# A change to a kernel

A Trainium2 kernel in raw Bass. Each change is traced through the code before it is run; then its result is given, and at the end why.

## The inputs

From the reference program:

~~~python
D_MODEL = 1024
BATCH = 1
SEQ = 256
DEPTH = 2
CHUNK = 64
Q_BLOCK = 128
RMS_EPS = 1e-6
LN_EPS = 1e-5
ROPE_THETA = 500000.0
ROPE_FRACTION = 4
DIFF_HEADS = D_MODEL // 256
DIFF_HEAD_DIM = 64
DIFF_WIDTH = DIFF_HEADS * 2 * DIFF_HEAD_DIM
CONV_CHANNELS = D_MODEL - DIFF_WIDTH
CONV_WIDTH = 31
SSM_CHANNELS = D_MODEL // 4
SSM_GROUP = 16
SSM_GROUPS = SSM_CHANNELS // SSM_GROUP
SSM_STATE = 64
DT_MIN = 1e-3
DT_MAX = 1e-1
MLA_V_DIM = 128
MLA_HEADS = (D_MODEL - SSM_CHANNELS) // MLA_V_DIM
MLA_NOPE_DIM = 128
MLA_ROPE_DIM = 64
MLA_Q_RANK = D_MODEL // 4
MLA_KV_RANK = D_MODEL // 8
MLA_ROPE_THETA = 10000.0
D_FF = -(-8 * D_MODEL // (3 * 256)) * 256
EVEN_IN = 3 * DIFF_WIDTH + 2 * CONV_CHANNELS
ODD_IN = SSM_CHANNELS + MLA_Q_RANK + MLA_KV_RANK + MLA_ROPE_DIM
GRID_W = 64
CTX_LEN = 256
HEAD_DIM = 64
NA_HEADS = 8
NA_WIN_H = 8
NA_WIN_W = 16
GQA_Q_HEADS = 8
GQA_KV_HEADS = 2
GQA_REP = GQA_Q_HEADS // GQA_KV_HEADS
NA_WIDTH = NA_HEADS * HEAD_DIM
EPS = 1e-6
def setup_inputs(seed=0):
    out = dict(first_inputs(seed))
    for name, value in second_inputs(seed + 1).items():
        if name != "x":
            out[name + "_2"] = value
    return out
def setup_inputs(seed=0):
    import zlib
    import numpy as np
    out = dict(_drawn_inputs(seed))
    spreads = {}
    factors = {'l0_mix_post': 2.814,
     'l0_subln': 3.302,
     'l0_conv_ln_g': 3.852,
     'l0_conv_ln_b': 3.678,
     'l0_ffn_pre': 3.1,
     'l0_ffn_post': 4.4,
     'l1_mix_pre': 4.204,
     'l1_mix_post': 5.059,
     'l1_a_re': 8.0,
     'l1_a_im': 2.829,
     'l1_log_dt': 3.027,
     'l1_b_re': 4.218,
     'l1_b_im': 3.778,
     'l1_c_re': 3.853,
     'l1_c_im': 4.103,
     'l1_b_glu': 8.0,
     'l1_q_norm': 8.0,
     'l1_kv_norm': 5.542,
     'l1_ffn_pre': 4.02,
     'l1_ffn_post': 6.093,
     'b_mod_2': 5.56,
     'norm1_2': 8.0,
     'na_rpb_2': 8.0,
     'q_gain_2': 8.0,
     'k_gain_2': 8.0,
     'norm2_2': 5.361,
     'final_norm_2': 2.82}
    for name, (base, spread) in spreads.items():
        noise = np.random.default_rng([zlib.crc32(name.encode()), seed]).standard_normal(out[name].shape)
        drawn = base * np.exp(spread * noise) if base else spread * noise
        out[name] = __import__('jax').numpy.asarray(drawn.astype(out[name].dtype))
    for name, factor in factors.items():
        out[name] = (out[name] * factor).astype(out[name].dtype)
    return out
~~~

## The kernel

This version passes the check below. Parts that the changes do not touch are left out, as marked.

~~~python
from contextlib import ExitStack
import numpy as np
import concourse.bass as bass
from concourse import mybir
F32 = mybir.dt.float32
F32R = mybir.dt.float32r
I32 = mybir.dt.int32
ALU = mybir.AluOpType
ACT = mybir.ActivationFunctionType
AX_X = mybir.AxisListType.X
P = 128
D = 1024
SEQ = 256
TT = SEQ // P
KD = D // P
FF = -(-8 * D // (3 * 256)) * 256
HALF = 1024
RING = 6
LINE = 24
GU_W = 256
FF_STEPS = FF // GU_W
GU_CH = KD * 2 * GU_W // HALF
# ... lines 23 to 34 left out
HD, NAH, GQH, GKV = 64, 8, 8, 2
RPB_R, RPB_C = 15, 31
CTX, XS = 0, 1
# ... lines 38 to 48 left out
    at, out = 0, {}
# ... lines 50 to 57 left out
    p, first = np.arange(P), np.array(WINDOWS)
# ... lines 59 to 69 left out
    strip, half = np.arange(P)[:, None] // 32, np.arange(48)[None, :] // 24
# ... lines 71 to 139 left out
        self.count, self.tiles, self.order, self.first, self.source = 0, {}, [], {}, {}
# ... lines 141 to 143 left out
    def gemm(self, name, w, widths, at=None, pair=None, halves=1, modulated=(), k_groups=None):
# ... lines 145 to 149 left out
        self.first[name] = self.count
        tiles, col, rows = [], 0, w.shape[0] // P
        for n, width in enumerate(widths):
# ... lines 153 to 165 left out
        self.tiles[name] = tiles
# ... lines 167 to 170 left out
        self.first[name] = self.count
# ... lines 172 to 175 left out
        self.first[name] = self.count
# ... lines 177 to 179 left out
        tile, part = divmod(self.mod_taken[l], KD // 2)
# ... lines 181 to 185 left out
    def split(self, end):
        return end - sum(j < end for j in self.whole)
    def end(self, name):
        at = self.order.index(name) + 1
        return self.first[self.order[at]] if at < len(self.order) else self.count
def build(nc, a, out):
    plan = Plan()
# ... lines 193 to 207 left out
    for s, l in ((CTX, 0), (XS, 0), (CTX, 1), (XS, 1)):
# ... lines 209 to 216 left out
        plan.gemm(f"o_{n}", a["w_o_2"][l], [512] * 2)
        f_in = a["w_ffn_in_2"][l]
        plan.ffn(f"ffn_{n}", f_in[:, 0:FF], f_in[:, FF:2 * FF], a["w_ffn_out_2"][l])
# ... lines 220 to 227 stand in the diff
    norm_no = {n: i for i, n in enumerate(NORMS)}
    RES = ["out0", "ffn0", "out1", "ffn1", "o_c0", "ffn_c0", "o_x0", "ffn_x0", "o_x1", "ffn_x1"]
    res_no = {n: i for i, n in enumerate(RES)}
    GATED = RES[4:]
    gate_no = {n: i for i, n in enumerate(GATED)}
    AHEAD = {"mix_c0": "ffn1", "mix_x0": "ffn_c0", "mix_c1": "ffn_x0"}
    EARLY = [*AHEAD, "mix_x1"]
    UNDIVIDED = {"mix0": None, "ffn0": "out0", "mix1": "ffn0", "ffn1": "out1"}
# ... lines 236 to 241 stand in the diff
    late_end = {n: late_base[n] + LATE_MOD[n][2] for n in LATE_MOD}
    FIRST_LOWS = 6
# ... lines 244 to 254 left out
    with ExitStack() as stack:
        def sb(name, shape, dt=F32, st=stack):
            return st.enter_context(nc.sbuf_tensor(name, shape, dt))
        def sem(name):
            return stack.enter_context(nc.semaphore(name))
# ... lines 260 to 263 left out
        mod = sb("mod", [P, 2, 4, 12, 2])
        small = sb("small", [P, 400])
        rdiag = sb("rdiag", [P, TT, P])
# ... lines 267 to 270 left out
        wh = sb("wh", [P, RING, HALF], F32R)
        wl = sb("wl", [P, RING, HALF], F32R)
        X = sb("X", [P, TT, D])
        Y = sb("Y", [P, TT, D])
        xh = sb("xh", [P, KD, SEQ], F32R)
        xl = sb("xl", [P, KD, SEQ], F32R)
        xf = sb("xf", [P, 2, 512])
        gain = sb("gain", [P, D])
# ... lines 279 to 284 left out
        C = extra[:, :].rearrange("p (t d) -> p t d", t=TT)
# ... lines 286 to 370 left out
        bias = view("b2", 2, NAH, 4, 32)
# ... lines 372 to 379 left out
        early = gates[:, 0, :].rearrange("p (t d) -> p t d", t=TT)
# ... lines 381 to 394 left out
        bank = [stack.enter_context(nc.psum_tensor(f"bank{i}", [P, 512], F32)) for i in range(8)]
# ... lines 396 to 400 left out
        gub, gub0 = bank[4:6], bank[0:2]
# ... lines 402 to 411 left out
        ident = C_("ident")
# ... lines 413 to 420 left out
        def words(t):
            return t.bitcast(F32)
# ... lines 423 to 428 left out
        sumsq, std, rstd, sumsq4, spare = scalars(TT), scalars(TT), scalars(TT), scalars(4), scalars(1)
# ... lines 430 to 437 left out
        nscale, csilu = scalars(8), scalars(16)
        dt, mag4, th, th4, th64, kf, cs, fre, fim, t8a, t8b, den = (scalars(8) for _ in range(12))
        ki = scalars(8).bitcast(I32)
        fgain = arena[:, 0:D]
# ... lines 442 to 448 stand in the diff
        tap_set, tap_used, tap_out = sem("tap_set"), sem("tap_used"), sem("tap_out")
        raw_loaded = [sem(f"raw_loaded{i}") for i in range(RING)]
        hi_ready, lo_ready, chunk_used = sem("hi_ready"), sem("lo_ready"), sem("chunk_used")
        const_set = sem("const_set")
        norm_ss, norm_std, norm_xn = sem("norm_ss"), sem("norm_std"), sem("norm_xn")
        norm_tr, norm_col, norm_xt, xt_split = sem("norm_tr"), sem("norm_col"), sem("norm_xt"), sem("xt_split")
        evac, o_rows, res_half = sem("evac"), sem("o_rows"), sem("res_half")
        y_half, res_ss, res_std, res_done = (sem(n) for n in ("y_half", "res_ss", "res_std", "res_done"))
        silu_ready, h_ready, hid_tr, hid_split = sem("silu_ready"), sem("h_ready"), sem("hid_tr"), sem("hid_split")
        dve_step, act_step = sem("dve_step"), sem("act_step")
        c_silu, c_set, disc_a, disc_v, b_bar, b_tr, b_ev = (sem(n) for n in ("c_silu", "c_set", "disc_a", "disc_v", "b_bar", "b_tr", "b_ev"))
        lam_p, lam_e = sem("lam_p"), sem("lam_e")
# ... lines 461 to 475 left out
        scale_set, bias_set, g_sq, g_std, head_scaled, qkv_ready, qt_tr, qt_ev = (
            sem(n) for n in ("scale_set", "bias_set", "g_sq", "g_std", "head_scaled", "qkv_ready", "qt_tr", "qt_ev"))
        gate_sig, m_ready, m_tr, m_ev, gate_mm, gate_set, fin_ss, fin_std, fin, fin_half, fin_root, fin_gain, fin_act, end_done = (
            sem(n) for n in ("gate_sig", "m_ready", "m_tr", "m_ev", "gate_mm", "gate_set", "fin_ss", "fin_std", "fin", "fin_half", "fin_root", "fin_gain", "fin_act", "end_done"))
        def pair_of(name, i):
            if name in ("in_c0", "in_x0", "in_x1") and i >= PRELUDE:
                return bank[4], bank[5]
            if name in ("uq", "ukv"):
                return bank[2 * ((i + (name == "ukv")) % 2)], bank[2 * ((i + (name == "ukv")) % 2) + 1]
            p = 2 * ((plan.first_pair[name] + i) % 3)
            return bank[p], bank[p + 1]
        def turn_banks(name):
# ... lines 488 to 496 left out
            return [b for b in bank[0:6] if b not in pair_of(job, 0)]
        mod_rows = rdiag.rearrange("p t c -> p (t c)")
        def window_rows(g, r):
            at = 64 * (r % 2) + WINDOWS[g]
# ... lines 501 to 509 stand in the diff
            def load_x(half, loaded):
                for t in range(TT):
                    sp.dma_start(X[:, t, half], a["x"][t * P:t * P + P, half]).then_inc(loaded, 16)
# ... lines 513 to 515 left out
            def slot_free(j):
                if j >= RING and j - RING in plan.whole:
                    sp.wait_ge(chunk_used, j - RING + 1)
                elif j >= RING:
                    sp.wait_ge(lo_ready, plan.split(j - RING + 1))
                    if j - RING < FIRST_LOWS:
                        sp.wait_ge(lo_first, j - RING + 1)
            def load(j):
                w, k, rows, col, width = plan.source[j]
                slot_free(j)
                dst = raw[:, j % RING, 0:rows * width].rearrange("p (k n) -> p k n", k=rows)
                src = w[k * P:(k + rows) * P, col:col + width].rearrange("(k p) n -> p k n", p=P)
                if rows > 1:
                    h = rows // 2
                    parts = [(dst[:, 0:h], src[:, 0:h]), (dst[:, h:], src[:, h:])]
                else:
                    h = width // 2
                    parts = [(dst[:, :, 0:h], src[:, :, 0:h]), (dst[:, :, h:], src[:, :, h:])]
# ... lines 534 to 688 left out
        def _(act):
            at = [0]
            def hi_until(end):
                for j in range(at[0], min(end, plan.count)):
                    if j in plan.whole:
                        continue
                    s = j % RING
                    n = size(j) if j in plan.source else HALF
                    first = 0
                    if j == 0:
                        first = n // 2
                        act.wait_ge(first_row_in, 16)
                        nc.scalar.activation(wh[:, s, 0:first], raw[:, s, 0:first], ACT.Copy).then_inc(first_row_hi, 1)
                    act.wait_ge(raw_loaded[s], 32 * (j // RING + 1))
                    if j >= RING:
                        act.wait_ge(chunk_used, j - RING + 1)
                    nc.scalar.activation(wh[:, s, first:n], raw[:, s, first:n], ACT.Copy).then_inc(hi_ready, 1)
                at[0] = max(at[0], end)
# ... lines 707 to 709 left out
            def step(ins):
                steps[0] += 1
                ins.then_inc(act_step, 1)
            def settle():
                act.wait_ge(act_step, steps[0])
# ... lines 715 to 718 left out
            def norm_roots(name, src, ready):
                n = norm_no[name]
                prepare_roots()
                for t in range(TT):
                    ready(t)
                    if TT * n + t:
                        act.wait_ge(norm_ss, TT * n + t)
                    nc.scalar.activation(xf.rearrange("p a b -> p (a b)"), src[:, t, :], ACT.Square,
                                         accum_out=sumsq[:, t:t + 1]).then_inc(norm_ss, 1)
# ... lines 728 to 735 stand in the diff
                    act.wait_ge(res_half, g + t + 1)
                    settle()
# ... lines 738 to 752 stand in the diff
                    act.wait_ge(norm_tr, 4 * early_no[name] + pair + 1)
                    for k in (2 * pair, 2 * pair + 1):
                        src = banks[pair][:, 256 * (k % 2):256 * (k % 2) + 256]
                        nc.scalar.activation(src, src, ACT.Identity, scale=scale(k), bias=shift(k)).then_inc(norm_xt, 1)
            def norm_high(name, gains, pairs):
                for pair in pairs:
                    if pair == 3:
                        act.wait_ge(xt_split, split_at[name] + 2)
                    for k in (2 * pair, 2 * pair + 1):
                        act.wait_ge(norm_col, KD * col_no[name] + k + 1)
                        nc.scalar.activation(xh[:, k, :], column(name, k), ACT.Identity, scale=V_(gains, k), bias=zero)\
                          .then_inc(norm_xt, 1)
# ... lines 765 to 814 left out
            def residual_done(name, t):
                act.wait_ge(res_done, TT * res_no[name] + t + 1)
# ... lines 817 to 1076 left out
            for c in range(SSM_T):
                nc.scalar.activation(yv[:, 256 * c:256 * c + 256], scratch[:, 256 * c:256 * c + 256], ACT.Sigmoid,
                                     bias=V_("b_glu", c)).then_inc(z_sig, 1)
            post_gemm("out1")
            undivided_norm("ffn1", "l1_ffn_pre", 3, plan.first["ffn1"])
            ffn("ffn1", sg1, ahead=lambda: norm_roots("mix_c0", C, lambda t: act.wait_ge(ctx_in, 16)))
# ... lines 1083 to 1096 stand in the diff
                    act.wait_ge(qt_tr, q + 1)
                    nc.scalar.activation(dst, src[:, :].rearrange("p (a b) -> p a b", a=2), ACT.Copy).then_inc(qt_ev, 1)
            def load_bias(l, part):
                table, n = bias.rearrange("p b h d u -> p (b h d u)"), slice(4 * P * part, 4 * P * part + 4 * P)
                act.dma_start(table[:, n], a["rpb"][l, :, n]).then_inc(bias_in, 16)
            def evac_in(name, s):
                n = ("c0", "x0", "c1", "x1").index(name)
                act.wait_ge(g_sq, n + 1)
                nc.scalar.activation(gsd, gsq, ACT.Sqrt, scale=1.0 / HD, bias=eps6).then_inc(g_std, 1)
            def half_block(s, l, ahead=lambda: None):
# ... lines 1107 to 1172 left out
                act.wait_ge(evac, plan.tile_no[f"in_{name}"] + 9)
# ... lines 1174 to 1176 left out
                for pair in range(4):
                    act.wait_ge(m_tr, 4 * n + pair + 1)
                    nc.scalar.activation(xh[:, 2 * pair:2 * pair + 2, :],
# ... lines 1180 to 1187 stand in the diff
                    if name != "x1" else [], ahead)
                tail(f"ffn_{name}")
            half_block(CTX, 0, lambda: norm_roots("mix_x0", X, lambda t: residual_done("ffn1", t)))
            half_block(XS, 0, lambda: norm_roots("mix_c1", C, lambda t: residual_done("ffn_c0", t)))
# ... lines 1192 to 1217 left out
        def _(dve):
            v = nc.vector
            steps = [0]
            def step(ins):
                steps[0] += 1
                ins.then_inc(dve_step, 1)
            def settle(back=0):
                dve.wait_ge(dve_step, steps[0] - back)
            def split(k, n, src, done):
                h = xh[:, k:k + n, :]
                shaped = src.rearrange("p (a b) -> p a b", a=n)
                step(v.tensor_copy(h, shaped))
                settle()
                v.tensor_tensor(xl[:, k:k + n, :], shaped, words(h), ALU.subtract).then_inc(done, 1)
            def norm_rows(name, src):
                n = norm_no[name]
                for t in range(TT):
                    dve.wait_ge(norm_std, TT * n + t + 1)
                    if name in EARLY:
                        step(v.reciprocal(rstd[:, t:t + 1], std[:, t:t + 1]))
                        settle()
# ... lines 1239 to 1271 stand in the diff
            def norm_backs(name):
                n = norm_no[name]
                for t in range(TT):
                    dve.wait_ge(norm_std, TT * n + t + 1)
                    v.reciprocal(back[:, t:t + 1], std[:, t:t + 1]).then_inc(norm_xn, 1)
                dve.wait_ge(norm_xn, TT * n + TT)
            def tile_done(name, i):
                dve.wait_ge(chunk_used, plan.tiles[name][i][2][-1][0] + 1)
            def take(name, i, put):
                tile_done(name, i)
                width = plan.tiles[name][i][1]
# ... lines 1283 to 1285 left out
            def post(name, banks, after_halves=lambda: None):
# ... lines 1287 to 1289 left out
                def product(n, t):
                    dve.wait_ge(res_ss, r + 2 * n + t + 1)
                    v.tensor_tensor(branch(n, t), banks[n][t][:, :], gain[:, 512 * n:512 * n + 512], ALU.mult)\
                     .then_inc(y_half, 1)
                def root(t):
                    dve.wait_ge(res_std, r // 2 + t + 1)
                    step(v.reciprocal(rstd[:, t:t + 1], std[:, t:t + 1]))
                    settle()
# ... lines 1298 to 1540 left out
                def scaled(out, x, factor):
                    step(v.scalar_tensor_tensor(out=out, in0=x, scalar=scale[:, t:t + 1], in1=factor, op0=ALU.mult, op1=ALU.mult))
# ... lines 1543 to 1818 left out
            def norm_scale(s, l, which):
                g = V_(f"norm{1 if which == 1 else 2}_{l}")
                v.scalar_tensor_tensor(out=as24(nscale), in0=mod_cols(l, which, s), scalar=1.0, in1=as24(g),
                                       op0=ALU.add, op1=ALU.mult).then_inc(scale_set, 1)
            def gate_spread(name, dst):
# ... lines 1824 to 1843 stand in the diff
                for t in range(TT):
                    for n in range(2):
# ... lines 1846 to 1849 left out
                    v.tensor_tensor(dst[:, t, 512:], accb[1][t][:, :], dst[:, t, 512:], ALU.add).then_inc(res_done, 1)
            def head_norm(name, s, l, first):
                n = ("c0", "x0", "c1", "x1").index(name)
                heads = GQH + GKV - first
                flat = p2.rearrange("p a b -> p (a b)")
                rows = gst_c1 if name == "c1" else gst
# ... lines 1856 to 1912 left out
            def half_block(s, l, last_addition=lambda: None, ahead=None):
# ... lines 1914 to 2037 left out
                gate_spread(f"o_{name}", gain)
                norm_scale(s, l, 4)
                m_split(2)
                m_split(3)
# ... lines 2042 to 2048 stand in the diff
                else:
                    ffn(f"ffn_{name}", sg2, h2, ahead=ahead)
                return lambda: gated_ffn(f"ffn_{name}", dst)
            ffn("ffn1", sg1, h1, mod_blocks("ffn1"), ahead=lambda: early_norm(CTX, 0))
            rest_of_mod("ffn1")
            add = half_block(CTX, 0, lambda: post("ffn1", accb), lambda: early_norm(XS, 0))
            add = half_block(XS, 0, add, lambda: early_norm(CTX, 1))
# ... lines 2056 to 2067 left out
            def last_root(t):
                dve.wait_ge(fin_std, t + 1)
                v.reciprocal(rstd[:, t:t + 1], std[:, t:t + 1]).then_inc(fin_root, 1)
                dve.wait_ge(fin_root, t + 1)
            def last_rows(t, n):
                half = slice(512 * n, 512 * n + 512)
                v.scalar_tensor_tensor(out=Y[:, t, half], in0=X[:, t, half], scalar=rstd[:, t:t + 1], in1=fgain[:, half], op0=ALU.mult,
                                       op1=ALU.mult).then_inc(fin, 1)
# ... lines 2076 to 2090 left out
        def _(pe):
            mm, tr = nc.tensor.matmul, nc.tensor.transpose
            def chunk_ready(j):
                pe.wait_ge(hi_ready, plan.split(j + 1))
                pe.wait_ge(lo_ready, plan.split(j + 1))
            def product(dst, x_hi, x_lo, w_hi, w_lo, first, last):
                mm(dst, x_hi, w_hi, start=first, stop=False, skip_group_check=True)
                mm(dst, x_lo, w_hi, start=False, stop=False, skip_group_check=True)
                return mm(dst, x_hi, w_lo, start=False, stop=last, skip_group_check=True)
# ... lines 2100 to 2122 left out
            def tile_chunk(name, i, part, shift=0, rows_done=None):
                width, parts = plan.tiles[name][i][1:]
                j, k0, rows = parts[part]
                if j < FIRST_LOWS:
                    first_chunk(name, i, part)
                    return
                chunk_ready(j)
                s = j % RING
                by_row = [(r, t) for t in range(TT) for r in range(rows)]
                by_weight = [(r, t) for r in range(rows) for t in range(TT)]
                for r, t in by_row if rows_done else by_weight:
                    k = k0 + r
                    first, last = part == 0 and r == 0, part == len(parts) - 1 and r == rows - 1
                    w, x = slice(r * width, (r + 1) * width), slice(t * P, t * P + P)
                    ins = product(pair_of(name, i)[t][:, 0:width], xh[:, shift + k, x], xl[:, shift + k, x],
                                  wh[:, s, w], wl[:, s, w], first, last)
# ... lines 2139 to 2144 stand in the diff
                for part, (j, k0, rows) in enumerate(parts):
                    chunk_ready(j)
# ... lines 2147 to 2176 left out
            def keep_pace(n, b):
                for _ in range(n):
                    mm(b[:, 0:P], ones[:, :], ones[:, :], start=True, stop=True, skip_group_check=True)
# ... lines 2180 to 2212 left out
            def turn(b, src, done):
                for i in range(2):
                    for t in range(TT):
                        ins = tr(b[:, 256 * i + P * t:256 * i + P * t + P], src(i, t), ident)
# ... lines 2217 to 2229 stand in the diff
                    if 0 in pairs:
                        pe.wait_ge(x_half, x_half_at[res] + TT)
                    else:
                        pe.wait_ge(res_done, TT * res_no[res] + TT)
                else:
                    pe.wait_ge(norm_xn, TT * n + TT)
                if name not in EARLY:
                    for k in range(2 * pairs[0], 2 * pairs[0] + 4):
                        for t in range(TT):
                            ins = tr(column(name, k)[:, P * t:P * t + P], rows[:, t, k * P:k * P + P], ident)
                        ins.then_inc(norm_col, 1)
                    return
                for pair in pairs:
                    if pair == 3 and AHEAD.get(name) in LATE_MOD:
                        pe.wait_ge(mod_ready, 4 * MOD_TURN[AHEAD[name]] + 4)
# ... lines 2245 to 2252 stand in the diff
                    if step > 1:
                        pe.wait_ge(h_ready, (0 if i is None else i * TT) + TT * (f * FF_STEPS + step))
                    for c in chunks:
                        pe.wait_ge(hi_ready, more + plan.split(j + c + 1))
# ... lines 2257 to 2263 stand in the diff
                                w = slice(k * 512, k * 512 + 512)
                                for t in range(TT):
# ... lines 2266 to 2269 left out
                            for k in range(2):
                                w = slice(k * 512, k * 512 + 512)
                                for t in range(TT):
                                    ins = mm(banks[t][:, :], xl[:, k, t * P:t * P + P], wh[:, s, w], start=False, stop=False,
                                             skip_group_check=True)
# ... lines 2275 to 2291 left out
                def down(j, i=None, step=0, first=False, last=False):
# ... lines 2293 to 2314 left out
                    for c in range(1 if last else 0, DN_CH):
                        pe.wait_ge(hi_ready, more + plan.split(j + c + 1))
                        pe.wait_ge(lo_ready, more + plan.split(j + c + 1))
# ... lines 2318 to 2320 left out
                        for n, t in ((0, 0), (1, 0), (0, 1), (1, 1)) if by_row else ((0, 0), (0, 1), (1, 0), (1, 1)):
# ... lines 2322 to 2324 left out
                            if by_row and (n, t) != (1, 1):
                                ins.then_inc(end_done, 1)
# ... lines 2327 to 2337 stand in the diff
                between()
                gate_up(j1, step=1, chunks=range(1, ahead_of_turn))
# ... lines 2340 to 2655 left out
            tile_chunk("out1", 0, 3)
            tile_chunk("out1", 1, 3, rows_done=out_rows)
            ahead_of_norm("mod1_norm", "ffn1")
# ... lines 2659 to 2668 stand in the diff
                    pe.wait_ge(gate_set, 2 * n)
                for k in range(KD):
                    ins = column_rows((scratch, modbank)[k // 4][:, P * (k % 4):P * (k % 4) + P],
                                      mod[:, l, k % 4, 2 * which + k // 4, s:s + 1])
                ins.then_inc(gate_mm, 1)
            def half_block(s, l, context_turn=None):
# ... lines 2675 to 2829 left out
                pe.wait_ge(evac, plan.tile_no[f"o_{name}"] - 2)
                for part in range(4):
                    x_ready(f"m_{name}", part + 1)
                    tile_chunk(f"o_{name}", 0, part)
                    if part == 0:
# ... lines 2835 to 2847 stand in the diff
            half_block(XS, 1, half_block(CTX, 1))
def kernel(**inputs):
# ... lines 2850 to 2859 left out
~~~

## The check

Each version is built for the chip and then run in the instruction-level simulator with its race detector on. The run must end, and the outputs must be finite and agree with the reference within bounds. A version can fail by a data race, a semaphore race, a deadlock, NaN or inf, wrong values, a read of memory that it has not written, or a refusal by the build. The simulator fills memory that was never written with NaN and refuses most reads of bytes that still belong to an earlier tile.

## Change 1, to the kernel above

~~~diff
--- before.py
+++ after.py
@@ -220,8 +220,8 @@
     FFNS = [n for n in plan.order if n.startswith("ffn")]
     split_at, n_split = {}, 0
     for n, pairs in (("mix0", 4), ("out0", 4), ("ffn0", 4), ("mix1", 4), ("lat1", 2), ("out1", 1), ("ffn1", 4),
-                     ("mix_c0", 4), ("y_c0", 4), ("m_c0", 4), ("ffn_c0", 4), ("mix_x0", 4), ("y_x0", 4), ("m_x0", 4),
-                     ("ffn_x0", 4), ("mix_c1", 4), ("mix_x1", 4), ("y_x1", 4), ("m_x1", 4), ("ffn_x1", 4)):
+                     ("mix_c0", 4), ("y_c0", 4), ("m_c0", 4), ("ffn_c0", 8), ("mix_x0", 4), ("y_x0", 4), ("m_x0", 4),
+                     ("ffn_x0", 8), ("mix_c1", 4), ("mix_x1", 4), ("y_x1", 4), ("m_x1", 4), ("ffn_x1", 8)):
         split_at[n] = n_split
         n_split += pairs
     NORMS = ["mix0", "ffn0", "mix1", "ffn1", "mix_c0", "ffn_c0", "mix_x0", "ffn_x0", "mix_c1", "mix_x1", "ffn_x1"]
@@ -236,6 +236,10 @@
     SPREAD = ["ffn_c0", "ffn_x0", "ffn_x1"]
     col_no = {n: i for i, n in enumerate([*UNDIVIDED, *SPREAD])}
     early_no = {n: i for i, n in enumerate(EARLY)}
+    xt_at, n_xt = {}, 0
+    for n in NORMS:
+        xt_at[n] = n_xt
+        n_xt += KD * (TT if n in SPREAD else 1)
     x_half_at = {n: TT * i for i, n in enumerate(RES[0:4])}
     late_no = {n: i for i, n in enumerate(LATE_MOD)}
     late_base = {n: sum(blocks for _, _, blocks in list(LATE_MOD.values())[:i]) for i, n in enumerate(LATE_MOD)}
@@ -442,7 +446,7 @@
         con_in, vec_in, row_in, b_in, glu_in = (sem(n) for n in ("con_in", "vec_in", "row_in", "b_in", "glu_in"))
         x_in, ctx_in, gain_in, fgain_in, bias_in = (sem(n) for n in ("x_in", "ctx_in", "gain_in", "fgain_in", "bias_in"))
         v_in = sem("v_in")
-        root_spread, norm_mid = sem("root_spread"), sem("norm_mid")
+        root_spread, norm_mid, half_col = sem("root_spread"), sem("norm_mid"), sem("half_col")
         out_stored, x_in1, ident_in, lo_first = sem("out_stored"), sem("x_in1"), sem("ident_in"), sem("lo_first")
         first_row_in, first_row_hi = sem("first_row_in"), sem("first_row_hi")
         x_half, out_rows, acc_done = sem("x_half"), sem("out_rows"), sem("acc_done")
@@ -501,9 +505,12 @@
             return vv[XS][at:at + 32, r // 2, :]
         def last_of(name, n):
             return plan.tiles[name][n][2][-1][0] + 1
-        spread_bank = bank[2:4]
         def column(name, k):
             return turn_banks(name)[k % 4][:, 256 * (k // 4):256 * (k // 4) + 256]
+        def column_half(name, k, t):
+            if t and k >= 4:
+                return bank[2 + k % 2][:, P * (k // 6):P * (k // 6) + P]
+            return column(name, k)[:, P * t:P * t + P]
         block = stack.enter_context(nc.Block())
         @block.sync
         def _(sp):
@@ -728,8 +735,8 @@
                     act.wait_ge(norm_ss, TT * n + t + 1)
                     nc.scalar.activation(std[:, t:t + 1], sumsq[:, t:t + 1], ACT.Sqrt, scale=1.0 / D, bias=eps6)\
                       .then_inc(norm_std, 1)
-            def gated_roots(name, src):
-                n, g = norm_no[name], TT * (gate_no[name] // 2)
+            def gated_halves(name, src):
+                g = TT * (gate_no[name] // 2)
                 flat = xf.rearrange("p a b -> p (a b)")
                 prepare_roots()
                 for t in range(TT):
@@ -738,15 +745,16 @@
                     step(nc.scalar.activation(flat[:, 0:512], src[:, t, 0:512], ACT.Square, accum_out=sumsq4[:, t:t + 1]))
                 settle()
                 step(nc.scalar.activation(sumsq4[:, 2:4], sumsq4[:, 0:2], ACT.Identity, scale=1.0 / D, bias=eps6))
-                hi_until(plan.first[name] + GU_CH + 1)
-                settle()
-                for t in range(TT):
-                    residual_done("o" + name[3:], t)
-                    act.wait_ge(norm_ss, TT * n + t)
-                    nc.scalar.activation(flat[:, 512:], src[:, t, 512:], ACT.Square, accum_out=sumsq[:, t:t + 1]).then_inc(norm_ss, 1)
-                    act.wait_ge(norm_ss, TT * n + t + 1)
-                    nc.scalar.activation(std[:, t:t + 1], sumsq[:, t:t + 1], ACT.Sqrt, scale=1.0 / D, bias=sumsq4[:, 2 + t:3 + t])\
-                      .then_inc(norm_std, 1)
+            def gated_root(name, src, t):
+                n = norm_no[name]
+                flat = xf.rearrange("p a b -> p (a b)")
+                settle()
+                residual_done("o" + name[3:], t)
+                act.wait_ge(norm_ss, TT * n + t)
+                nc.scalar.activation(flat[:, 512:], src[:, t, 512:], ACT.Square, accum_out=sumsq[:, t:t + 1]).then_inc(norm_ss, 1)
+                act.wait_ge(norm_ss, TT * n + t + 1)
+                nc.scalar.activation(std[:, t:t + 1], sumsq[:, t:t + 1], ACT.Sqrt, scale=1.0 / D, bias=sumsq4[:, 2 + t:3 + t])\
+                  .then_inc(norm_std, 1)
             def norm_turned(name, scale, shift):
                 n, banks = norm_no[name], turn_banks(name)
                 for pair in range(KD // 2):
@@ -1083,14 +1091,26 @@
             hi_until(plan.end("ffn1") + RING - 2)
             def mod_col(l, which, k, s):
                 return mod[:, l, k % 4, 2 * which + k // 4, s:s + 1]
-            def mod_norm(name, s, l, shift, meanwhile):
-                gated_roots(name, (C, X)[s])
-                meanwhile()
-                g = SPREAD.index(name)
-                for k in range(KD):
-                    act.wait_ge(norm_mid, KD * g + k + 1)
-                    nc.scalar.activation(xh[:, k, :], column(name, k), ACT.Identity, bias=mod_col(l, shift, k, s))\
-                      .then_inc(norm_xt, 1)
+            def mod_norm(name, s, l, shift):
+                src, g, first = (C, X)[s], SPREAD.index(name), plan.first[name]
+                def shifted_high(t, pairs):
+                    rows = slice(t * P, t * P + P)
+                    for k in range(2 * pairs[0], 2 * pairs[-1] + 2):
+                        act.wait_ge(norm_mid, KD * (TT * g + t) + k + 1)
+                        nc.scalar.activation(xh[:, k, rows], column_half(name, k, t), ACT.Identity, bias=mod_col(l, shift, k, s))\
+                          .then_inc(norm_xt, 1)
+                hi_until(first + 2)
+                gated_halves(name, src)
+                gated_root(name, src, 0)
+                hi_until(first + 3)
+                shifted_high(0, (0, 1))
+                hi_until(first + 4)
+                shifted_high(0, (2,))
+                gated_root(name, src, 1)
+                shifted_high(0, (3,))
+                hi_until(first + RING)
+                for pair in range(4):
+                    shifted_high(1, (pair,))
             def evac_qk(name, s, first, last):
                 for b, (dst, src) in list(enumerate(qk_banks(name, s)))[first:last]:
                     q = qt_at[name] + b
@@ -1180,8 +1200,7 @@
                                          turn_banks(f"m_{name}")[pair][:, :].rearrange("p (a b) -> p a b", a=2),
                                          ACT.Copy).then_inc(m_ev, 1)
                 tail(f"o_{name}")
-                mod_norm(f"ffn_{name}", s, l, 3,
-                         lambda: hi_until(plan.end(f"o_{name}") + RING))
+                mod_norm(f"ffn_{name}", s, l, 3)
                 if name != "x1":
                     act.wait_ge(xt_split, split_at[f"m_{name}"] + 4)
                 ffn(f"ffn_{name}", sg2, [lambda part=part: load_bias(("c0", "x0").index(name), part) for part in range(4)]
@@ -1239,33 +1258,59 @@
                         v.tensor_scalar(early[:, t, :], src[:, t, :], rstd[:, t:t + 1], None, ALU.mult).then_inc(norm_xn, 1)
                     else:
                         v.reciprocal(rstd[:, t:t + 1], std[:, t:t + 1]).then_inc(norm_xn, 1)
-            def spread_norm(name, shift):
+            def spread_norm(name, shift, last_rows):
                 n, g = norm_no[name], SPREAD.index(name)
-                norm_rows(name, None)
+                def root(t):
+                    dve.wait_ge(norm_std, TT * n + t + 1)
+                    v.reciprocal(rstd[:, t:t + 1], std[:, t:t + 1]).then_inc(norm_xn, 1)
+                def spread_root(t):
+                    dve.wait_ge(root_spread, TT * g + t + 1)
+                    step(v.tensor_copy(rdiag[:, t, :], bank[2][:, 2 * P:3 * P]))
+                    settle()
+                def scaled(t, pair):
+                    rows = slice(t * P, t * P + P)
+                    for k in (2 * pair, 2 * pair + 1):
+                        dve.wait_ge(half_col, 3 * g + (1, 2 + t)[k >= 4])
+                        v.scalar_tensor_tensor(out=column_half(name, k, t), in0=column_half(name, k, t), scalar=nscale[:, k:k + 1],
+                                               in1=rdiag[:, t, :], op0=ALU.mult, op1=ALU.mult).then_inc(norm_mid, 1)
+                def low(t, pair):
+                    rows = slice(t * P, t * P + P)
+                    for k in (2 * pair, 2 * pair + 1):
+                        dve.wait_ge(norm_xt, xt_at[name] + KD * t + k + 1)
+                        ins = v.scalar_tensor_tensor(out=xl[:, k, rows], in0=column_half(name, k, t), scalar=shift(k),
+                                                     in1=words(xh)[:, k, rows], op0=ALU.add, op1=ALU.subtract)
+                        ins.then_inc(xt_split, 1) if k % 2 else step(ins)
                 dve.wait_ge(scale_set, n - 3)
-                for t in range(TT):
-                    dve.wait_ge(root_spread, TT * g + t + 1)
-                    step(v.tensor_copy(rdiag[:, t, :], spread_bank[t][:, 0:P]))
-                settle()
-                for pair in range(4):
-                    for k in (2 * pair, 2 * pair + 1):
-                        dve.wait_ge(norm_col, KD * col_no[name] + k + 1)
-                        v.scalar_tensor_tensor(out=column(name, k), in0=column(name, k), scalar=nscale[:, k:k + 1],
-                                               in1=rdiag.rearrange("p t c -> p (t c)"), op0=ALU.mult, op1=ALU.mult).then_inc(norm_mid, 1)
-                    for k in (2 * pair, 2 * pair + 1):
-                        dve.wait_ge(norm_xt, KD * n + k + 1)
-                        ins = v.scalar_tensor_tensor(out=xl[:, k, :], in0=column(name, k), scalar=shift(k), in1=words(xh)[:, k, :],
-                                                     op0=ALU.add, op1=ALU.subtract)
-                        ins.then_inc(xt_split, 1) if k % 2 else step(ins)
+                root(0)
+                spread_root(0)
+                scaled(0, 0)
+                scaled(0, 1)
+                low(0, 0)
+                scaled(0, 2)
+                low(0, 1)
+                last_rows()
+                scaled(0, 3)
+                low(0, 2)
+                low(0, 3)
+                root(1)
+                spread_root(1)
+                scaled(1, 0)
+                scaled(1, 1)
+                low(1, 0)
+                scaled(1, 2)
+                low(1, 1)
+                low(1, 2)
+                scaled(1, 3)
+                low(1, 3)
             def norm_splits(name):
                 n = norm_no[name]
                 for pair in range(KD // 2):
-                    dve.wait_ge(norm_xt, KD * n + 2 * pair + 2)
+                    dve.wait_ge(norm_xt, xt_at[name] + 2 * pair + 2)
                     split(2 * pair, 2, turn_banks(name)[pair][:, :], xt_split)
             def norm_low(name, gains, pairs):
                 for pair in pairs:
                     for k in (2 * pair, 2 * pair + 1):
-                        dve.wait_ge(norm_xt, KD * norm_no[name] + k + 1)
+                        dve.wait_ge(norm_xt, xt_at[name] + k + 1)
                         ins = v.scalar_tensor_tensor(out=xl[:, k, :], in0=column(name, k), scalar=V_(gains, k), in1=words(xh)[:, k, :],
                                                      op0=ALU.mult, op1=ALU.subtract)
                         ins.then_inc(xt_split, 1) if k % 2 else step(ins)
@@ -1824,20 +1869,23 @@
                 dve.wait_ge(gate_mm, gate_no[name] + 1)
                 for i, b in enumerate((scratch, modbank)):
                     v.tensor_copy(dst[:, 512 * i:512 * i + 512], b[:, :]).then_inc(gate_set, 1)
+            def gated_rows(name, dst, n, t):
+                half = slice(512 * n, 512 * n + 512)
+                b = pair_of(name, n)[t]
+                if (n, t) == (1, 0):
+                    dve.wait_ge(o_rows, gate_no[name] // 2 + 1)
+                else:
+                    tile_done(name, n)
+                step(v.tensor_tensor(b[:, :], b[:, :], gain[:, half], ALU.mult))
+                settle()
+                ins = v.tensor_tensor(dst[:, t, half], b[:, :], dst[:, t, half], ALU.add)
+                ins.then_inc(res_done if n == 1 else res_half, 1)
+                if t == TT - 1:
+                    v.engine_nop().then_inc(evac, 1)
             def gated_gemm(name, dst):
                 dve.wait_ge(gate_set, 2 * gate_no[name] + 2)
-                for n in range(2):
-                    half = slice(512 * n, 512 * n + 512)
-                    for t, b in enumerate(pair_of(name, n)):
-                        if (n, t) == (1, 0):
-                            dve.wait_ge(o_rows, gate_no[name] // 2 + 1)
-                        else:
-                            tile_done(name, n)
-                        step(v.tensor_tensor(b[:, :], b[:, :], gain[:, half], ALU.mult))
-                        settle()
-                        ins = v.tensor_tensor(dst[:, t, half], b[:, :], dst[:, t, half], ALU.add)
-                        ins.then_inc(res_done if n == 1 else res_half, 1)
-                    v.engine_nop().then_inc(evac, 1)
+                for n, t in ((0, 0), (0, 1), (1, 0)):
+                    gated_rows(name, dst, n, t)
             def gated_ffn(name, dst):
                 dve.wait_ge(gate_set, 2 * gate_no[name] + 2)
                 dve.wait_ge(chunk_used, plan.end(name))
@@ -2042,7 +2090,8 @@
                 dst = (C, X)[s]
                 gate_spread(f"ffn_{name}", gain2)
                 gated_gemm(f"o_{name}", dst)
-                spread_norm(f"ffn_{name}", lambda k: mod[:, l, k % 4, 6 + k // 4, s:s + 1])
+                spread_norm(f"ffn_{name}", lambda k: mod[:, l, k % 4, 6 + k // 4, s:s + 1],
+                            lambda: gated_rows(f"o_{name}", dst, 1, 1))
                 if f"ffn_{name}" in LATE_MOD:
                     ffn(f"ffn_{name}", sg2, h2, mod_blocks(f"ffn_{name}"), ahead=ahead)
                     rest_of_mod(f"ffn_{name}")
@@ -2139,6 +2188,21 @@
                     if rows_done and (r, t) == (rows - 1, 0):
                         ins.then_inc(rows_done, 1)
                 ins.then_inc(chunk_used, 1)
+            def tile_rows(name, i, t, after):
+                width, parts = plan.tiles[name][i][1:]
+                x = slice(t * P, t * P + P)
+                for part, (j, k0, rows) in enumerate(parts):
+                    chunk_ready(j)
+                    s = j % RING
+                    for r in range(rows):
+                        w, k = slice(r * width, (r + 1) * width), k0 + r
+                        ins = product(pair_of(name, i)[t][:, 0:width], xh[:, k, x], xl[:, k, x], wh[:, s, w], wl[:, s, w],
+                                      part == 0 and r == 0, part == len(parts) - 1 and r == rows - 1)
+                    if t == TT - 1:
+                        ins.then_inc(chunk_used, 1)
+                    elif part == len(parts) - 1:
+                        ins.then_inc(o_rows, 1)
+                    after(part)
             def turned_tile(name, i, grouped):
                 pe.wait_ge(evac, plan.tile_no[name] + i - 2)
                 parts = plan.tiles[name][i][2]
@@ -2217,13 +2281,8 @@
                 ins.then_inc(done, 1)
             def rows_turn(name, pairs=range(4)):
                 n = norm_no[name]
-                rows = early if name in EARLY else C if name == "ffn_c0" else X
-                if name in SPREAD:
-                    if 0 in pairs:
-                        pe.wait_ge(res_half, TT * (gate_no[f"o{name[3:]}"] // 2 + 1))
-                    else:
-                        pe.wait_ge(res_done, TT * res_no[f"o{name[3:]}"] + TT)
-                elif name == "mix0":
+                rows = early if name in EARLY else X
+                if name == "mix0":
                     pe.wait_ge((x_in1, x_in)[0 in pairs], 16 * TT)
                 elif name in UNDIVIDED:
                     res = UNDIVIDED[name]
@@ -2245,8 +2304,46 @@
                     if name == "mix_x1" and pair == 2:
                         pe.wait_ge(evac, plan.tile_no["in_c1"] + 2)
                     turn(turn_banks(name)[pair], lambda i, t: rows[:, t, (2 * pair + i) * P:(2 * pair + i + 1) * P], norm_tr)
+            def half_turn(name, half, ts):
+                rows = C if name == "ffn_c0" else X
+                for t in ts:
+                    if half:
+                        pe.wait_ge(res_done, TT * res_no[f"o{name[3:]}"] + t + 1)
+                    else:
+                        pe.wait_ge(res_half, TT * (gate_no[f"o{name[3:]}"] // 2) + t + 1)
+                    for k in range(4 * half, 4 * half + 4):
+                        ins = tr(column_half(name, k, t), rows[:, t, k * P:k * P + P], ident)
+                ins.then_inc(half_col, 1)
+            def root_row(name, t):
+                pe.wait_ge(norm_xn, TT * norm_no[name] + t + 1)
+                tr(bank[2][:, 2 * P:3 * P], rstd[:, t:t + 1].broadcast_to([P, P]), ident).then_inc(root_spread, 1)
             def ffn(name, h, between=lambda: None, ahead=None):
                 f, j0 = FFNS.index(name), plan.first[name]
+                def gate_up_rows(t, after):
+                    x = slice(t * P, t * P + P)
+                    at = split_at[name] + 4 * t
+                    for c in range(GU_CH):
+                        pe.wait_ge(hi_ready, plan.split(j0 + c + 1))
+                        pe.wait_ge(lo_ready, plan.split(j0 + c + 1))
+                        s = (j0 + c) % RING
+                        if c == 0:
+                            pe.wait_ge(norm_xt, xt_at[name] + KD * t + 2)
+                            for k in range(2):
+                                w = slice(k * 512, k * 512 + 512)
+                                mm(gub0[t][:, :], xh[:, k, x], wh[:, s, w], start=k == 0, stop=False, skip_group_check=True)
+                                mm(gub0[t][:, :], xh[:, k, x], wl[:, s, w], start=False, stop=False, skip_group_check=True)
+                            pe.wait_ge(xt_split, at + 1)
+                            for k in range(2):
+                                ins = mm(gub0[t][:, :], xl[:, k, x], wh[:, s, k * 512:k * 512 + 512], start=False, stop=False,
+                                         skip_group_check=True)
+                        else:
+                            pe.wait_ge(xt_split, at + c + 1)
+                            for r in range(2):
+                                k, w = 2 * c + r, slice(r * 512, r * 512 + 512)
+                                ins = product(gub0[t][:, :], xh[:, k, x], xl[:, k, x], wh[:, s, w], wl[:, s, w], False, k == KD - 1)
+                        if t == TT - 1:
+                            ins.then_inc(chunk_used, 1)
+                        after(c)
                 def gate_up(j, i=None, step=0, x_name=None, chunks=range(GU_CH)):
                     more = 0 if i is None else i * RING
                     banks = gub if step else gub0
@@ -2257,7 +2354,7 @@
                         pe.wait_ge(lo_ready, more + plan.split(j + c + 1))
                         s = (j + c) % RING
                         if x_name and c == 0:
-                            pe.wait_ge(norm_xt, KD * norm_no[x_name] + 2)
+                            pe.wait_ge(norm_xt, xt_at[x_name] + 2)
                             if x_name in UNDIVIDED:
                                 pe.wait_ge(y_half, 4 * res_no[UNDIVIDED[x_name]] + 4)
                             for k in range(2):
@@ -2327,11 +2424,19 @@
                             elif ending and (n, t) != (1, 1):
                                 ins.then_inc(acc_done, 1)
                         ins.then_inc(chunk_used, 1)
-                gate_up(j0, x_name=name, chunks=range(1))
                 if name in UNDIVIDED:
+                    gate_up(j0, x_name=name, chunks=range(1))
                     x_ready(name, 2)
                     rows_turn(name, (2, 3))
-                gate_up(j0, x_name=name, chunks=range(1, GU_CH))
+                    gate_up(j0, x_name=name, chunks=range(1, GU_CH))
+                else:
+                    def last_root(c):
+                        if c == 2:
+                            half_turn(name, 1, (1,))
+                        if c == 3:
+                            root_row(name, 1)
+                    gate_up_rows(0, last_root)
+                    gate_up_rows(1, lambda c: None)
                 j1 = j0 + GU_CH
                 ahead_of_turn = GU_CH - 1 if name in UNDIVIDED else GU_CH // 2
                 gate_up(j1, step=1, chunks=range(1))
@@ -2659,10 +2764,6 @@
             ffn("ffn1", h1, lambda: mod_turn(2), "mix_c0")
             def column_rows(dst, column):
                 return tr(dst, column.broadcast_to([P, P]), ident)
-            def root_rows(name):
-                for t in range(TT):
-                    pe.wait_ge(norm_xn, TT * norm_no[name] + t + 1)
-                    column_rows(spread_bank[t][:, 0:P], rstd[:, t:t + 1]).then_inc(root_spread, 1)
             def gate_rows(name, s, l, which):
                 n = gate_no[name]
                 if n % 2:
@@ -2835,13 +2936,16 @@
                         m_turns(1)
                 gate_rows(f"ffn_{name}", s, l, 5)
                 pe.wait_ge(evac, plan.tile_no[f"o_{name}"] - 1)
-                for part in range(4):
-                    tile_chunk(f"o_{name}", 1, part, rows_done=o_rows if part == 3 else None)
-                rows_turn(f"ffn_{name}", (0, 1))
-                pe.wait_ge(gate_set, 2 * gate_no[f"ffn_{name}"] + 2)
-                rows_turn(f"ffn_{name}", (2, 3))
-                root_rows(f"ffn_{name}")
-                keep_pace(8, gub0[0])
+                tile_rows(f"o_{name}", 1, 0, lambda part: None)
+                def first_root(part):
+                    if part == 0:
+                        pe.wait_ge(gate_set, 2 * gate_no[f"ffn_{name}"] + 2)
+                        half_turn(f"ffn_{name}", 0, (0, 1))
+                    if part == 1:
+                        half_turn(f"ffn_{name}", 1, (0,))
+                    if part == 2:
+                        root_row(f"ffn_{name}", 0)
+                tile_rows(f"o_{name}", 1, 1, first_root)
                 ffn(f"ffn_{name}", h2, ahead={"c0": "mix_x0", "x0": "mix_c1"}.get(name))
             half_block(CTX, 0)
             half_block(XS, 0)
~~~

### Trace

1. The hunks, in order.
- `split_at`: 8 `xt_split` counts for ffn_c0, ffn_x0 and ffn_x1.
- `xt_at`: `norm_xt` bases, 16 per SPREAD name and 8 otherwise.
- `half_col`: new semaphore. `spread_bank` goes; `column_half` arrives and uses banks 2 and 3 for t=1, k≥4.
- ACT: `gated_roots` becomes `gated_halves` plus `gated_root`; `mod_norm` goes row half by row half, with `hi_until` calls between.
- DVE: new `spread_norm` order; `gated_rows` is split out and its (1,1) call comes late. `norm_splits` and `norm_low` use `xt_at`.
- PE: `tile_rows`, `half_turn`, `root_row` and `gate_up_rows` are new; `root_rows` and the `keep_pace` call go.

2. Counts. For one ffn name, `low` runs 4 pairs for each t and increments `xt_split` on odd k. That gives 8, matching the table. PE waits for `at + c + 1` with `at = split_at[name] + 4 * t`, so 1..4 and then 5..8; DVE issues the lows as (0,0..3), (1,0..3). ACT's `norm_xt` is 8 per t, 16 in all, as in `xt_at`. `norm_mid` waits use `KD * (TT * g + t) + k + 1`, 16 per name. `half_col` gets three increments per name: half 0, (1, t=0), (1, t=1). `scaled` waits for 3g+1, 3g+2, 3g+3. `evac` still gets one nop per n, at t=1. `o_rows` gets one per block. All agree. Any omitted line that counts `norm_xt` or `xt_split` cannot be seen.

3. Do the o-tile matmuls still read xh while ACT overwrites it? `tile_rows(...,1,0)` reads rows 0..127 and `tile_rows(...,1,1)` reads rows 128..255. ACT's first write is `xh[:, k, rows]` with t=0, after `norm_mid`. That follows `root_row(0)`, issued after part 2 of the t=1 pass, so every t=0 matmul is earlier; MATMULs complete in program order by the Trainium skill's TensorE page. t=1 rows are written only after `root_row(1)`, in the next job. xl follows the same split. Disjoint rows close this.

4. Can the ring stall? Let F be `plan.first` of the ffn; o tile 1 owns chunks F-4..F-1, and GU_CH is 4.
- `hi_until(F+2)`: chunk F+1 waits `chunk_used` ≥ F-4, met by tile 0.
- PE's t=0 pass needs high parts to F-1, all covered by that call, and frees nothing.
- `gated_root(0)` waits `res_done` of (1,0), which waits `o_rows`, given at the end of the t=0 pass.
- `hi_until(F+3)` needs chunk F-4 used: t=1 part 0. `hi_until(F+4)` needs F-3: part 1.
- After part 1, `half_turn(1,(0,))` needs `res_done` t=0; after part 2, `root_row(0)` needs `norm_xn`, hence ACT's Sqrt, which precedes `hi_until(F+3)`.
- `hi_until(F+6)` needs F-1 used: part 3.
`gate_up_rows(0)` holds F..F+3 without releasing them, and six slots hold that. The low parts are produced in omitted lines; the printed waits ask nothing of them beyond F+3.

5. Does the late (1,1) evacuation form a cycle? DVE order is scaled(0,0), scaled(0,1), low(0,0), scaled(0,2), low(0,1), `last_rows`, scaled(0,3). `last_rows` waits only for PE's part 3. ACT gives k=0..3, then k=4,5 from scaled(0,2), then `gated_root(1)` waits for `last_rows`, then k=6,7. PE's c=2 waits for low(0,2), which comes after `last_rows`, then does `half_turn(1,(1,))`; c=3 waits for low(0,3), needing ACT's k=6,7. DVE then does `root(1)`, fed by `gated_root(1)`. `root_row(1)` follows c=3 and the t=1 scaling starts. Every edge points backwards, so no cycle.

6. PSUM banks on PE. Old code kept columns live beside `gub0` = banks 0,1 and roots in 2,3, and wrote columns before o tile 1 was evacuated. The list of `turn_banks` for ffn names is left out; that behaviour places the columns outside banks 0..3 and o tile 1 in (0,1) or (2,3). If (2,3): `root_row(0)` writes bank 2 after (1,0) was evacuated, while PE accumulates t=1 in bank 3; bank 3 gets transposes only after `res_done` t=1. If (0,1): `gate_up_rows(0)` writes bank 0 after (1,0), and DVE reads bank 1 for (1,1); bank 1 gets t=1 only after low(1,0). Both fit. The wait on `gate_set` now precedes both column turns.

7. Roots share bank 2 columns 256..383; `column_half` for k=4,6 uses bank 2 columns 0..255 and k=5,7 bank 3. Could PE write bank 2 while DVE copies root 0? The copy is settled before scaled(0,0), and PE's next write to bank 2 waits for the later `res_done` t=1. Root 1 is written before `spread_root(1)` and PE writes neither bank again before the lows finish. The PSUM page's zero region clears bits rather than data, and no accumulation is open in those banks then.

8. ACT against DVE, same bank. With column k at list entry k%4, t=0: DVE's scaled(0,2) touches entries 0,1 after low(0,0) waited for ACT k=0,1; ACT is at 2,3. scaled(0,3) touches 2,3 after low(0,1) saw k=3. At t=1, scaled(1,2) is banks 2,3 for k=4,5; scaled(1,3) puts k=6,7 into the same banks. Could it meet ACT's reads of k=4,5? `low(1,2)` stands before it and waits for both. Then ACT k=6 is in bank 2 while DVE scales k=7 in bank 3, and low k=6 waits for ACT's k=6. Separate in each trip.

9. Step 1 of the ffn writes bank 4,5 through `gub`, possibly column banks. `gate_up_rows(1)` at c=3 waits for `split_at + 8`, which is the last low; ACT's reads precede it. Closed.

10. Operands: transposes of fp32 [128,128] into fp32 banks are the old form; `scalar_tensor_tensor` has one PSUM tensor input, with rdiag or xh in SBUF. rstd, rdiag, nscale and sumsq4 are each written and waited for before reading (`norm_xn`, `settle()` in `spread_root`, `scale_set`, `settle()` in `gated_root`). `gain` still holds o's gate at the late (1,1), because the ffn gate goes to `gain2`. `norm_col` loses SPREAD counts, but those stood after the UNDIVIDED ones and only SPREAD used them.

11. Forecast: no printed path yields a cycle, overlap or miscount. The riskiest new access is scaled(1,3) reusing banks 2,3 under ACT's t=1 reads, closed by `low(1,2)` before it. Remaining risk sits in omitted users of the changed counts. A pass is expected.

Verdict before the run: it passes the check (chance of passing: 82 in 100).

### Result

The version passed the check. It also gave the right result on a Trainium2 chip.

## Why change 1 passed

A near version failed with a data race:

~~~text
PsumBankConflict: PSUM bank conflict (core 0): PE WRITE(bank6) and the earlier Activation READ(bank6) both use PSUM bank 6, partitions 0-31, and nothing orders them: the earlier instruction is Activation instruction #601 and engine PE is only synchronized with Activation instructions through #598.
Prior Instruction I-3649 : ACT Activation wait:S[norm_mid]>=7 out=[dt.float32r@xh_set+1536:[[2048, 128], [1, 128]]] in=[dt.float32@bank6_set+256:[[512, 128], [1, 128]], dt.float32@mod_set+62:[[192, 128], [1, 1]], 1, 0] func=ActivationFunctionType.Identity  update:S[norm_xt]++1
[cut]
~~~

From that version to this one (the hunks that bear on the fault; one other is left out):

~~~diff
--- before.py
+++ after.py
@@ -506,7 +506,10 @@
         def last_of(name, n):
             return plan.tiles[name][n][2][-1][0] + 1
-        spread_bank = bank[2:4]
         def column(name, k):
             return turn_banks(name)[k % 4][:, 256 * (k // 4):256 * (k // 4) + 256]
+        def column_half(name, k, t):
+            if t and k >= 4:
+                return bank[2 + k % 2][:, P * (k // 6):P * (k // 6) + P]
+            return column(name, k)[:, P * t:P * t + P]
         block = stack.enter_context(nc.Block())
         @block.sync
@@ -1095,5 +1098,5 @@
                     for k in range(2 * pairs[0], 2 * pairs[-1] + 2):
                         act.wait_ge(norm_mid, KD * (TT * g + t) + k + 1)
-                        nc.scalar.activation(xh[:, k, rows], column(name, k)[:, rows], ACT.Identity, bias=mod_col(l, shift, k, s))\
+                        nc.scalar.activation(xh[:, k, rows], column_half(name, k, t), ACT.Identity, bias=mod_col(l, shift, k, s))\
                           .then_inc(norm_xt, 1)
                 hi_until(first + 2)
@@ -1269,5 +1272,5 @@
                     for k in (2 * pair, 2 * pair + 1):
                         dve.wait_ge(half_col, 3 * g + (1, 2 + t)[k >= 4])
-                        v.scalar_tensor_tensor(out=column(name, k)[:, rows], in0=column(name, k)[:, rows], scalar=nscale[:, k:k + 1],
+                        v.scalar_tensor_tensor(out=column_half(name, k, t), in0=column_half(name, k, t), scalar=nscale[:, k:k + 1],
                                                in1=rdiag[:, t, :], op0=ALU.mult, op1=ALU.mult).then_inc(norm_mid, 1)
                 def low(t, pair):
@@ -1275,5 +1278,5 @@
                     for k in (2 * pair, 2 * pair + 1):
                         dve.wait_ge(norm_xt, xt_at[name] + KD * t + k + 1)
-                        ins = v.scalar_tensor_tensor(out=xl[:, k, rows], in0=column(name, k)[:, rows], scalar=shift(k),
+                        ins = v.scalar_tensor_tensor(out=xl[:, k, rows], in0=column_half(name, k, t), scalar=shift(k),
                                                      in1=words(xh)[:, k, rows], op0=ALU.add, op1=ALU.subtract)
                         ins.then_inc(xt_split, 1) if k % 2 else step(ins)
@@ -1293,8 +1296,11 @@
                 spread_root(1)
                 scaled(1, 0)
-                for pair in range(4):
-                    if pair < 3:
-                        scaled(1, pair + 1)
-                    low(1, pair)
+                scaled(1, 1)
+                low(1, 0)
+                scaled(1, 2)
+                low(1, 1)
+                low(1, 2)
+                scaled(1, 3)
+                low(1, 3)
             def norm_splits(name):
                 n = norm_no[name]
@@ -2307,9 +2313,9 @@
                         pe.wait_ge(res_half, TT * (gate_no[f"o{name[3:]}"] // 2) + t + 1)
                     for k in range(4 * half, 4 * half + 4):
-                        ins = tr(column(name, k)[:, P * t:P * t + P], rows[:, t, k * P:k * P + P], ident)
+                        ins = tr(column_half(name, k, t), rows[:, t, k * P:k * P + P], ident)
                 ins.then_inc(half_col, 1)
             def root_row(name, t):
                 pe.wait_ge(norm_xn, TT * norm_no[name] + t + 1)
-                tr(spread_bank[t][:, 0:P], rstd[:, t:t + 1].broadcast_to([P, P]), ident).then_inc(root_spread, 1)
+                tr(bank[2][:, 2 * P:3 * P], rstd[:, t:t + 1].broadcast_to([P, P]), ident).then_inc(root_spread, 1)
             def ffn(name, h, between=lambda: None, ahead=None):
                 f, j0 = FFNS.index(name), plan.first[name]
~~~

The tightest place is the second row half of columns 4 to 7, which PE transposes while ACT is still working on the first row half.

In `last_root`, `if c == 2: half_turn(name, 1, (1,))` runs after `res_done` for t=1. At that point ACT may still be reading t=0 columns 6 and 7; `shifted_high(0, (3,))` comes after `gated_root(name, src, 1)`. The near version wrote the t=1 transposes into `column(name, k)`, the same banks as those reads. Its message shows this: PE writes bank6 while an Activation read of bank6, waiting `norm_mid` >= 7 (k=6, t=0, first norm), is not ordered before it.

This version sends them elsewhere: `if t and k >= 4: return bank[2 + k % 2][:, P * (k // 6):P * (k // 6) + P]`. ACT reads no t=0 column in banks 2 and 3.

Sharing banks 2 and 3 among k=4..7 then needs DVE and ACT kept apart there, so the order became `low(1, 1)`, `low(1, 2)`, `scaled(1, 3)`: `low(1, 2)` waits for ACT's k=4 and k=5 before k=6 and k=7 are scaled.

The rule is in the message and the PSUM page: two engines on one bank and quadrant must be ordered, whatever the columns.

The trace in hindsight. The forecast was right. Steps 6 to 8 decided it, though the trace never set PE's c=2 transposes against ACT's pending t=0 reads of k=6,7; "Both fit" covers the bank choice only.

Step 4 holds as far as it is printed: after `hi_until(first + 2)` every high part up to F+1 has been issued, whatever ran before, and `tile_rows` increments `chunk_used` only for t=1. What cannot be seen is whether the left-out lines of `tail(f"o_{name}")`, which precedes that call on ACT, wait for a chunk of tile 1.

Step 6 is false in "bank 1 gets t=1 only after low(1,0)": for t=1, `gate_up_rows` issues its first matmuls into `gub0[1]` after the wait on `norm_xt` and before the wait on `xt_split`. Its conclusion stands, because ACT's t=1 columns follow `scaled(1, 0)`, which DVE issues after `last_rows()`.

Step 7 is right that PE's next write to bank 2 waits for `res_done` t=1: between `root_row` for t=0 and that turn, PE writes only `pair_of(name, 1)[1]`, an odd bank, and `gub0[0]`, which is bank 0.

Steps 6 and 8 rest on the unprinted `turn_banks`. The pass settles the doubts over omitted counts and ring order.

To carry over. When a PSUM transpose is split into row halves, check each new PE write against the other engines' pending reads of the same bank in the earlier half, since disjoint columns do not separate them; then check the order among columns moved into a shared bank.
